# A change to a kernel

A Trainium2 kernel in raw Bass. Each change is traced through the code before it is run; then its result is given, and at the end why.

## The inputs

From the reference program:

~~~python
D_MODEL = 1024
BATCH = 1
SEQ = 512
DEPTH = 1
CHUNK = 64
D_MIX = D_MODEL
D_A = D_MIX // 2
D_B = D_MIX - D_A
H_A = 8
DH_A = D_A // H_A
H_B = 8
DH_B = D_B // H_B
SGU_BLOCK = 128
Q_BLOCK = 128
D_FF = 2816
N_SUB = 3
OFF_Z_A = 0
OFF_Q = 2 * D_A
OFF_K = OFF_Q + D_B
OFF_V = OFF_K + D_B
OFF_F = OFF_V + D_B
N_IN = OFF_F + H_B
EPS = 1e-6
NEG_INF = -1e30
_first_inputs = first_inputs
_narrow_inputs = first_inputs
D_MIX_2 = D_MODEL
D_RWKV = D_MIX_2 // 2
D_CONV = D_MIX_2 - D_RWKV
HEAD_SIZE = 64
N_HEADS = D_RWKV // HEAD_SIZE
LORA_W = 64
LORA_A = 64
LORA_G = 128
CONV_WIDTH = 31
D_SHIFT = 3 * D_RWKV + LORA_W + LORA_A + LORA_G
D_IN = D_SHIFT + 2 * D_CONV
RMS_EPS = 1e-6
GN_EPS = 64e-5
LN_EPS = 1e-5
DECAY_SCALE = math.exp(-0.5)
_first_inputs_2 = second_inputs
_narrow_inputs_2 = second_inputs
DEPTH_3 = 2
ROPE_THETA = 10000.0
A_HEADS = D_MODEL // 128
A_HEAD_DIM = 64
D_A_3 = A_HEADS * A_HEAD_DIM
IDX_HEADS = 8
IDX_DIM = 32
TOPK_MAX = 256
B_HEADS = D_MODEL // 256
def setup_inputs(seed=0):
    out = dict(first_inputs(seed))
    for name, value in second_inputs(seed + 1).items():
        if name != "x":
            out[name + "_2"] = value
    for name, value in third_inputs(seed + 2).items():
        if name != "x":
            out[name + "_3"] = value
    return out
def setup_inputs(seed=0):
    import zlib
    import numpy as np
    out = dict(_drawn_inputs(seed))
    spreads = {}
    factors = {'ffn1_norm_post_2': 2.754,
     'g_mix_3': 8.0,
     'lam_q1_3': 8.0,
     'lam_k1_3': 8.0,
     'lam_q2_3': 8.0,
     'lam_k2_3': 8.0,
     'g_subln_3': 25.296,
     'g_ffn_3': 8.0,
     'g_final_3': 8.881}
    for name, (base, spread) in spreads.items():
        noise = np.random.default_rng([zlib.crc32(name.encode()), seed]).standard_normal(out[name].shape)
        drawn = base * np.exp(spread * noise) if base else spread * noise
        out[name] = jnp.asarray(drawn.astype(out[name].dtype))
    for name, factor in factors.items():
        out[name] = (out[name] * factor).astype(out[name].dtype)
    return out
~~~

## The kernel

This version passes the check below. Parts that the changes do not touch are left out, as marked.

~~~python
from contextlib import ExitStack
import numpy as np
import concourse.bass as bass
from concourse import mybir
F32 = mybir.dt.float32
F32R = mybir.dt.float32r
BF16 = mybir.dt.bfloat16
ACT = mybir.ActivationFunctionType
ALU = mybir.AluOpType
AX = mybir.AxisListType.X
P = 128
S = 512
D = 1024
KD = D // P
FF = 2816
KF = FF // P
# ... lines 17 to 25 left out
ORDER = [4, 5, 6, 7, 0, 1, 2, 3]
# ... lines 27 to 33 left out
    def add(self, name, k=1):
        self.n[name] = self.n.get(name, 0) + k
        return self.n[name]
class Chain:
    def __init__(self, eng, sem):
        self.eng, self.sem, self.n = eng, sem, 0
# ... lines 40 to 52 left out
    return dict(kind="ffn", name=name, pre=pre, shift=shift, post=post,
                units=[(name + "_gu", KF), (name + "_down", DOWN)])
def mix_sub(kind, name, pre, shift, post, layer=0):
# ... lines 56 to 61 left out
    return dict(kind=kind, name=name, pre=pre, shift=shift, post=post, layer=layer,
                units=units + [(name + "_out", 4)])
# ... lines 64 to 76 left out
def build_program(nc, T, plan):
    n_w = len(stream(plan))
    ctx = ExitStack()
    def sb(name, shape, dt=F32):
        return ctx.enter_context(nc.sbuf_tensor(name, shape, dt))
    with ctx:
        X = sb("X", [P, KD, S])
        RAW = sb("RAW", [P, 2, UNIT])
        WH = sb("WH", [P, 2, UNIT], F32R)
        WL = sb("WL", [P, 2, UNIT], F32R)
        A = sb("A", [P, KF, S])
        R = sb("R", [P, S])
        R0 = sb("R0", [P, S])
        V = sb("V", [P, S])
        with nc.sbuf_tensor("DECAY", [P, S], F32R) as DECAY:
            pass
        SG = sb("SG", [P, 2, S])
        ONES = sb("ONES", [P, P])
        PV = sb("PV", [P, T["pv"].shape[1]])
        CV = sb("CV", [P, VECTORS * KD])
        CN = sb("CN", [P, T["cn"].shape[1]])
        sb("LINE", [P, 8])
        E = sb("E", [P, 16, S])
        with nc.sbuf_tensor("HH", [P, KD, S], F32R) as HH, nc.sbuf_tensor("HL", [P, KD, S], F32R) as HL, \
             nc.sbuf_tensor("AH", [P, 2, 2, S], F32R) as AH, nc.sbuf_tensor("AL", [P, 2, 2, S], F32R) as AL:
            pass
        G = sb("G", [P, 24, S])
        Y, SQ = A[:, 0:KD, :], A[:, KD:2 * KD, :]
        PS = [ctx.enter_context(nc.psum_tensor(f"PS{b}", [P, S], F32)) for b in range(8)]
        cols, cn = T["cols"], T["cncols"]
        sems = {}
        def sem(name):
            if name not in sems:
                sems[name] = ctx.enter_context(nc.semaphore(name))
            return sems[name]
        def col(name, m, n=1):
            for what, at in (("shift", 0), ("pre", KD), ("post", 2 * KD)):
                if name.startswith(what) and name[len(what):].isdigit():
                    c = int(name[len(what):]) * 3 * KD + at + m
                    return CV[:, c:c + n]
            return PV[:, cols[name] + m:cols[name] + m + n]
# ... lines 118 to 125 left out
        w_hi, w_lo, w_used = sem("w_hi"), sem("w_lo"), sem("w_used")
        ada_used, cv_read, cv_ready, sc_ready = sem("ada_used"), sem("cv_read"), sem("cv_ready"), sem("sc_ready")
        params = sem("params")
        sq_added = sem("sq_added")
        sq_done, stat_done, ln_done = sem("sq_done"), sem("stat_done"), sem("ln_done")
        r0_done, r_done = sem("r0_done"), sem("r_done")
# ... lines 132 to 137 stand in the diff
        def ada_raw(a):
            n = a % ADA_SLOTS
            return (G if ADA_FIRST > a >= ADA_SLOTS else E)[:, 4 * n:4 * n + 4, :].rearrange("p a b -> p (a b)")
        def ada_unit(a):
# ... lines 142 to 148 left out
        def out_wait(eng, t, sub, j):
            if sub["kind"] == "ffn":
                if j < KD - 1:
                    eng.wait_ge(out_done, t("out") + j + 1)
                else:
                    eng.wait_ge(w_used, t("w"))
            elif j % 2 == 0:
                eng.wait_ge(out_done, t("out") + j // 2 + 1)
            else:
# ... lines 158 to 163 stand in the diff
        P_AT = [0, 128, 384, 768]
        K_AT = [0, 512, 1024, 896]
        STAT_AT = {3: (0, 1), 2: (2, 3), 0: (4, 5), 1: (6, 7)}
        PART_STATS = [slice(0, 2), slice(2, 6), slice(6, 8)]
# ... lines 168 to 178 left out
        def two_halves(x):
            flat = x.rearrange("p a s -> p (a s)")
            return [flat[:, 0:5 * S // 2], flat[:, 5 * S // 2:5 * S]]
# ... lines 182 to 209 left out
        def pe_attention(pe, t, pairs, before_scores=lambda n: None, before_turns=lambda: None, beside={}, add=None,
# ... lines 211 to 223 left out
            def scores(n, part):
# ... lines 225 to 229 left out
                if g >= 1:
                    pe.wait_ge(exp_done, 3 * (g - 1) + part + 1)
# ... lines 232 to 302 left out
        def act_attention(act, t, pairs, beside={}, between=lambda n: None, after_scores=lambda n: None):
            g0, e0 = t("pairs"), t("turns_done")
            slots, turns, last_turn = turn_plan(pairs, beside)
            def exps(n, part):
# ... lines 307 to 309 left out
                act.wait_ge(neg_ready, 3 * g + part + 1)
# ... lines 311 to 321 left out
            def copy_turned(n, k):
# ... lines 323 to 332 left out
                nc.scalar.activation(to, src, ACT.Copy).then_inc(pt_evac, 1)
# ... lines 334 to 346 left out
        def dve_attention(dve, t, pairs, chain, beside={}, between=lambda n: None, meanwhile=lambda n: None):
            g0 = t("pairs")
            slots, turns, _ = turn_plan(pairs, beside)
            def maxima(n, part):
# ... lines 351 to 353 left out
                dve.wait_ge(scores_done, 3 * g + part + 1)
# ... lines 355 to 359 left out
                nc.vector.tensor_scalar(ATT[:, g % 2, 1, PART_STATS[part]], ATT[:, g % 2, 0, PART_STATS[part]], -pair["scale"],
                                        None, ALU.mult).then_inc(neg_ready, 1)
            def weigh(n, part):
# ... lines 363 to 365 left out
                dve.wait_ge(exp_done, 3 * g + part + 1)
# ... lines 367 to 408 left out
        def pe_token_unit(pe, t, h, w, u, banks, free=lambda i: None, order=range(NT)):
            h["unit_arrives"](w + u)
            wh, wl = (x[:, (w + u) % 2, :].rearrange("p (k c) -> p k c", k=4) for x in (WH, WL))
# ... lines 412 to 420 left out
            last.then_inc(w_used, 1)
            if u == 1:
                t.add("tokens", TOKEN_BLOCKS)
        def act_token_blocks(act, t, used, evacuate, order=range(NT)):
            tokens = t.add("tokens", TOKEN_BLOCKS) - TOKEN_BLOCKS
            for n, i in enumerate(order):
                if n < TOKEN_BLOCKS:
                    act.wait_ge(token_done, tokens + n + 1)
                else:
                    act.wait_ge(w_used, used)
# ... lines 431 to 438 left out
        K_ORDER = {"mix1": [2, 3, 0, 1, 4, 5, 6, 7], "mix3": [2, 4, 0, 1, 5, 6, 7, 3]}
# ... lines 440 to 453 left out
        def pool_mix1(pool):
            if plan["ada"]:
                pool.wait_ge(ada_used, ADA)
            pool.wait_ge(w_used, M1_START)
            pool.wait_ge(hl_done, M1_HL)
            pool.dma_start(WT1, T["sgu_w"]).then_inc(m1_loads, 16)
            for x, name in ((LNG, "ln_g"), (LNB, "ln_b"), (SGB, "sgu_b")):
                pool.dma_start(x, T[name]).then_inc(m1_loads, 16)
        def pe_mix1(pe, t, sub, h):
# ... lines 463 to 465 left out
            wh, wl = h["blocks"](w)
            for k in range(KD):
                pe.wait_ge(hl_done, t("hl") - KD + k + 1)
                last = h["mm3"](PS[0][:], wh[:, k, :], wl[:, k, :], HH[:, k, :], HL[:, k, :], k == 0, k == KD - 1)
            last.then_inc(w_used, 1)
# ... lines 471 to 484 left out
            for what in "uvqka":
# ... lines 486 to 491 left out
                else:
                    for u in range(2):
                        h["unit_arrives"](at + u)
                        banks = [pe_bank(pe, t, j + 2 * u + c) for c in range(2)]
# ... lines 496 to 505 left out
            pe_attention(pe, t, pairs_fox(), before_turns=lambda: pe.wait_ge(r_done, t("norms")), before_attend=sums_before)
            h["norm"](4, bank=PS[1], part=(2, 3))
            t.add("w", 11)
        def act_mix1(act, t, sub, h):
            w, split, chain = t("w"), h["split"], h["chain"]
            def done(n):
                act.wait_ge(w_used, w + n + 1)
# ... lines 513 to 527 left out
            for n in (5, 6):
                done(n)
                for c in range(2):
                    m = 2 * (n - 5) + c
                    nc.scalar.activation(Q1[:, m, :], PS[(9 + m) % 8][:], ACT.Copy, scale=0.125).then_inc(proj_evac, 1)
                split(w + n + 2)
                if n == 5:
# ... lines 535 to 537 left out
                    nc.scalar.activation(ST1[:, :, 8], ST1[:, :, 8], ACT.Exp, scale=-0.5).then_inc(ln_r0, 1)
                    chain(nc.scalar.activation(F2, F2, ACT.Exp, scale=-1.0))
                    nc.scalar.activation(F2, F2, ACT.Ln, bias=1.0).then_inc(lf_done, 1)
            for n in (7, 8):
                done(n)
                for c in range(2):
                    m = 2 * (n - 7) + c
                    nc.scalar.activation(K1[:, m, :], PS[(13 + m) % 8][:], ACT.Copy).then_inc(proj_evac, 1)
# ... lines 546 to 548 left out
            for m in range(4):
                act.wait_ge(ya_ready, m + 1)
                nc.scalar.activation(SQ[:, m, :], YA1[:, m, :], ACT.Square).then_inc(sq_done, 1)
            act_token_blocks(act, t, w + 11, lambda i: nc.scalar.activation(
                VA1[:, i, :], PS[(17 + i) % 8][:], ACT.Copy).then_inc(proj_evac, 1), (3, 0, 1, 2))
# ... lines 554 to 556 left out
            def square(m):
                act.wait_ge(pv_evac, m + 1)
                nc.scalar.activation(SQ[:, m, :], YB1[:, m, :], ACT.Square).then_inc(sq_done, 1)
# ... lines 560 to 565 left out
        def dve_mix1(dve, t, sub, h):
# ... lines 567 to 571 left out
            base = t("proj")
            for i in range(NT):
                dve.wait_ge(proj_evac, base + 6 + i)
# ... lines 575 to 605 left out
            nc.vector.tensor_tensor(NCR[96:104, :], NC1, NCR[0:8, :].bitcast(F32), ALU.subtract).then_inc(nc_ready, 1)
# ... lines 607 to 618 left out
            lo = h["low"](Y, order=K_ORDER["mix1"])
            def gated(n):
                if n == 0:
                    split(w + 12)
                if n in (0, 1):
                    for m in (2 * n, 2 * n + 1):
                        nc.vector.scalar_tensor_tensor(Y[:, m, :], YA1[:, m, :], col("gnorm_a", m), R[:], ALU.mult, ALU.mult)\
                            .then_inc(t_ready, 1)
                if n == 4:
                    lo(2)
                    lo(3)
# ... lines 630 to 697 left out
        def pair_dsa(m):
            return dict(two=True, q=lambda i: QA3[:, m, i * P:(i + 1) * P], k=lambda w: KA3[:, m, 0:w],
                        added=lambda x, i: [(IDB[:], MK3[:, SC_AT[i]:SC_AT[i] + (i + 1) * P] if i else MKB[:], 0)],
                        scale=0.125, v=lambda x, k: VA3[:, k, (2 * m + x) * 64:(2 * m + x + 1) * 64],
# ... lines 702 to 707 left out
        def pool_mix3(pool, name):
            w0, hl0 = starts[name]
            pool.wait_ge(hl_done, hl0)
            pool.wait_ge(w_used, w0)
            for to, n in zip(ROPE[64] + ROPE[32], ("cos64", "sin64", "cos32", "sin32")):
                pool.dma_start(to, T[n]).then_inc(m3_loads, 16)
# ... lines 714 to 723 left out
        def pe_mix3(pe, t, sub, h):
# ... lines 725 to 732 left out
            def aux(key):
                n = AUX3.index(key)
                if n >= 2:
                    kind, before = AUX3[n - 2]
# ... lines 737 to 750 left out
            def between(u):
# ... lines 752 to 763 left out
            wh, wl = h["blocks"](w)
            ps = bank(0)
            for k in range(KD):
                pe.wait_ge(hl_done, t("hl") - KD + k + 1)
# ... lines 768 to 771 left out
            last.then_inc(w_used, 1)
# ... lines 773 to 823 left out
        def act_mix3(act, t, sub, h):
            w, split, turns0, dots0 = t("w"), h["split"], t("turns"), t("dots")
            def read_dots(u, c):
                for i, hd in DOTS_AFTER.get((u, c), []):
# ... lines 828 to 831 left out
                    nc.scalar.activation(SG[:, n % 2, 0:(i + 1) * P], PS[BANK3["dots", (i, hd)]][:, 0:(i + 1) * P],
                                         ACT.Relu, scale=float(32 ** -0.5)).then_inc(dots_read, 1)
            def token_blocks(u):
                act_token_blocks(act, t, w + u + 1, lambda i: nc.scalar.activation(
                    TOKENS3[u][0][:, i, :], PS[bank3(PROJ3[u][i])][:], ACT.Copy).then_inc(proj_evac, 1))
            for u in range(U3 - 1):
# ... lines 838 to 843 left out
                act.wait_ge(w_used, w + u + 1)
# ... lines 845 to 867 left out
            def sub_square(j):
                act.wait_ge(pv_evac, g0 + j + 1)
                nc.scalar.activation(SQ[:, j, :], OB3[:, j, :], ACT.Square).then_inc(sub_squared, 1)
# ... lines 871 to 873 left out
            def beside_scores(n):
                if n == 7:
                    act.wait_ge(sub_read, t.add("sub_read"))
                    h["chain"](nc.scalar.activation(R0[:], V[:], ACT.Ln))
                    nc.scalar.activation(R0[:], R0[:], ACT.Exp, scale=-0.5).then_inc(sub_r0, 1)
# ... lines 879 to 894 left out
        def dve_mix3(dve, t, sub, h):
# ... lines 896 to 949 left out
            lo = h["low"](Y, order=K_ORDER["mix3"])
            def meanwhile(n):
# ... lines 952 to 954 left out
                if n == 7:
                    dve.wait_ge(sub_summed, t.add("sub"))
                    bank = turn_bank(t, turn_plan(PAIRS3, SUB_AT)[0], ("beside", 6, 0))
                    nc.vector.tensor_scalar(V[:], bank[:], 1.0 / P, None, ALU.mult).then_inc(sub_read, 1)
            def between(n):
# ... lines 960 to 963 left out
                if n == 7:
# ... lines 965 to 967 left out
                    nc.vector.scalar_tensor_tensor(R[:], R[:], 1.5, R0[:], ALU.add, ALU.mult).then_inc(sub_root, 1)
# ... lines 969 to 984 left out
        DECAY = float(np.exp(-0.5))
# ... lines 986 to 1067 left out
        def stepper(eng, name):
            order = {"pe": pe_steps, "act": act_steps, "dve": dve_steps}[name]
# ... lines 1070 to 1086 left out
        def pool_mix2(pool):
            w0, hl0 = starts["m2"]
            pool.wait_ge(hl_done, hl0)
            pool.wait_ge(w_used, w0)
            pool.dma_start(LU2, T["lora_up"]).then_inc(m2_loads, 16)
            pool.dma_start(GU2, T["g_up"]).then_inc(m2_loads, 16)
            pool.dma_start(LEVELS[:, 0:7 * CH], T["levels"]).then_inc(m2_loads, 16)
# ... lines 1094 to 1300 left out
        def act_mix2(act, t, sub, h):
# ... lines 1302 to 1305 left out
            for u in range(U2):
                act.wait_ge(w_used, w + u + 1)
                split(w + u + 2)
                if u < 4:
                    if u >= 2:
                        act.wait_ge(glu_done, u - 1)
                    ac(SG[:, u % 2, :], PS[(2 * u + 1) % 8][:], ACT.Sigmoid).then_inc(gate_done, 1)
                else:
                    for c in range(2):
# ... lines 1315 to 1317 left out
                        ac(RP2[:, q % 4, 1:], PS[(2 * u + c) % 8][:], ACT.Copy).then_inc(proj_evac, 1)
# ... lines 1319 to 1383 left out
            for m in range(4):
                after("dve", "c out", m)
                ac(Y[:, 4 + m, :], C2[:, m, :], ACT.Silu, bias=col("conv_ln_b", m)).then_inc(silu2, 1)
            act.wait_ge(silu2, 4)
            h["high"](Y, given=KD, ready=lambda m: m < 4 and after("dve", "out", m))
        def dve_mix2(dve, t, sub, h):
# ... lines 1390 to 1399 left out
            def shift(q):
# ... lines 1401 to 1404 left out
                v.scalar_tensor_tensor(dest, V[:], col("mu", q), now, ALU.mult, ALU.add).then_inc(shifted, 1)
                dve.wait_ge(shifted, q + 1)
            for u in range(U2):
                split(w + u + 2)
                if u < 4:
                    dve.wait_ge(gate_done, u + 1)
                    v.tensor_tensor(glu(u, TAPS - 1), PS[2 * u % 8][:], SG[:, u % 2, :], ALU.mult).then_inc(glu_done, 1)
# ... lines 1412 to 1459 left out
            raise_(v.tensor_tensor(R2, R2, CC2, ALU.mult), "scaled")
# ... lines 1461 to 1551 left out
            lo = h["low"](Y)
# ... lines 1553 to 1596 left out
        def _(sp):
            sp.dma_start(PV[:], T["pv"]).then_inc(params, 16)
            sp.dma_start(ONES[:], T["ones"]).then_inc(params, 16)
            if plan["ada"]:
                for a in range(ADA_FIRST):
                    sp.dma_start(ada_raw(a), T["ada"][a]).then_inc(first_loaded[a], 16)
                    if a == 1:
                        sp.dma_start(X[:], T["x"].rearrange("(m p) s -> p m s", p=P)).then_inc(x_loaded, 16)
            else:
                sp.dma_start(X[:], T["x"].rearrange("(m p) s -> p m s", p=P)).then_inc(x_loaded, 16)
            sp.dma_start(CN[:], T["cn"]).then_inc(cn_loaded, 16)
# ... lines 1608 to 1619 left out
            final = T["final_reads"]
            for m in range(KD):
                sp.wait_ge(t_ready if plan["final"] else x_done, final + (m + 1 if plan["final"] else KD))
                sp.dma_start(T["out"][m * P:(m + 1) * P, :], (Y if plan["final"] else X)[:, m, :]).then_inc(stored, 16)
            sp.wait_ge(stored, 16 * KD)
        @block.gpsimd
        def _(pool):
            if plan["ada"]:
                def load_ada(a, i=0):
                    pool.wait_ge(ada_used, a - ADA_SLOTS + 1 + i)
                    src = T["ada"][bass.ds(a + i, 1), :, :].rearrange("o p n -> (o p) n")
# ... lines 1631 to 1637 left out
        def _(pe):
            t = Tally()
            def mm3(out, wh, wl, xh, xl, start, stop):
                nc.tensor.matmul(out, wh, xh, start=start, stop=False)
                nc.tensor.matmul(out, wh, xl, start=False, stop=False)
                return nc.tensor.matmul(out, wl, xh, start=False, stop=stop)
            def blocks(w):
                return (WH[:, w % 2, :].rearrange("p (b c) -> p b c", c=P),
                        WL[:, w % 2, :].rearrange("p (b c) -> p b c", c=P))
            def unit_arrives(w, i=0):
                pe.wait_ge(w_hi, w + 1 + i)
                pe.wait_ge(w_lo, w + 1 + i)
            def project(w, banks, first=False, between=lambda c: None):
                wh, wl = blocks(w)
                def block(c, k):
                    return mm3(PS[banks[c]][:], wh[:, KD * c + k, :], wl[:, KD * c + k, :],
                               HH[:, k, :], HL[:, k, :], k == 0, k == KD - 1)
                if first:
                    for k in range(KD):
                        pe.wait_ge(hl_done, t("hl") - KD + k + 1)
                        block(0, k)
                        last = block(1, k)
                    last.then_inc(w_used, 1)
                    return
                for c in range(2):
                    for k in range(KD):
                        last = block(c, k)
                    if c == 1:
                        last.then_inc(w_used, 1)
                    between(c)
            def norm(n=KD, src=None, order=None, weights=None, bank=None, part=None):
                e = t("norms") if part and part[0] else t.add("norms")
                src = SQ if src is None else src
                bank = PS[4 + e % 2] if bank is None else bank
                for j in part or range(n):
                    pe.wait_ge(sq_done, t.add("sq"))
                    if j == 0 and e >= 2:
                        pe.wait_ge(r_done, e - 1)
                    m = order[j] if order else j
                    last = nc.tensor.matmul(bank[:], ONES[:] if weights is None else weights,
                                            src[:, m, :], start=j == 0, stop=j == n - 1)
                if j == n - 1:
                    last.then_inc(stat_done, 1)
            def norm_added():
                e = t.add("norms")
                t.add("sq", KD)
                pe.wait_ge(sq_added, t.add("added"))
                nc.tensor.matmul(PS[4 + e % 2][:], ONES[:], SQ[:, ORDER[0], :], start=True, stop=False)
                pe.wait_ge(sq_done, t("sq"))
                nc.tensor.matmul(PS[4 + e % 2][:], ONES[:], SQ[:, ORDER[-1], :], start=False, stop=True).then_inc(stat_done, 1)
            def keep_clock(n):
                for _ in range(n):
                    nc.tensor.matmul(PS[4 + (t("norms") + 1) % 2][:], ONES[:], CN[:, 0:S], start=True, stop=True)
            def ada(a, i=0):
                raw = ada_unit(a)
                for c in range(2):
# ... lines 1694 to 1697 left out
                            nc.tensor.matmul(out, raw[:, c, k, :], PV[:, cols["silu_c"] + k:cols["silu_c"] + k + 1],
                                             start=k == 0, stop=k == KD - 1)
                    else:
                        if a < ADA_FIRST or c == 0:
# ... lines 1702 to 1707 stand in the diff
                def gate_up(u, i=0):
                    unit_arrives(w + u, i)
                    if u >= 2:
                        pe.wait_ge(act_ready, base + u - 1 + i)
                    project(w + u, (2 * (u % 2), 2 * (u % 2) + 1), first=u == 0)
                    if with_ada and 2 <= u < KF - 4:
                        ada(ADA_FIRST + u - 2, i)
                    elif with_ada and u >= KF - 4:
# ... lines 1716 to 1722 stand in the diff
                        gate_up(u, i)
                for u in range(KF - 4, KF):
                    gate_up(u)
                w = t.add("w", KF)
                t.add("act_ready", KF)
                def down(u, i=0):
                    unit_arrives(w + u, i)
                    pe.wait_ge(ah_done, t("ah") + u + 1 + i)
                    pe.wait_ge(al_done, t("ah") + u + 1 + i)
                    wh, wl = blocks(w + u)
                    for m in ORDER:
                        if u == 0 and m == 0:
                            pe.wait_ge(act_ready, t("act_ready"))
# ... lines 1736 to 1739 left out
                        for k in range(2):
                            last = mm3(PS[m][:], wh[:, KD * k + m, :], wl[:, KD * k + m, :],
# ... lines 1742 to 1745 left out
                    last.then_inc(w_used, 1)
# ... lines 1747 to 1754 left out
            def out_projection(order):
                w = t("w")
                t.add("hl", KD)
                for u in range(4):
                    unit_arrives(w + u)
                    wh, wl = blocks(w + u)
# ... lines 1761 to 1763 left out
                    for c, k in pairs:
                        m = ORDER[2 * u + c]
                        if u == 0 and c == 0:
                            pe.wait_ge(hl_done, t("hl") - KD + order.index(k) + 1)
                        last = mm3(PS[m][:], wh[:, KD * c + k, :], wl[:, KD * c + k, :],
                                   HH[:, k, :], HL[:, k, :], k == order[0], k == order[-1])
                        if k == order[-1]:
                            last.then_inc(w_used if c else out_done, 1)
# ... lines 1772 to 1781 left out
            for s, sub in enumerate(plan["subs"]):
                if plan["ada"] and s == 0:
                    pe.wait_ge(cv_read, 1)
                if sub["kind"] == "ffn":
                    ffn(sub, s)
                else:
                    pe_mixers[sub["kind"]](pe, t, sub, dict(mm3=mm3, blocks=blocks, unit_arrives=unit_arrives,
                                                           project=project, norm=norm, keep_clock=keep_clock))
                    out_projection(K_ORDER.get(sub["kind"], list(range(KD))))
                if sub["post"]:
                    norm_added()
                    keep_clock(6)
                    t.add("y_evac", len(post_copies(s)))
                if plan["ada"] and s == 0:
                    pe.wait_ge(y_evac, t("y_evac"))
# ... lines 1797 to 1802 stand in the diff
                        keep_clock(3)
                        pe.wait_ge(r_done, t("norms"))
                        keep_clock(2)
        @block.scalar
        def _(act):
            t = Tally()
            chain = Chain(act, sem("act_chain"))
            def split(w, i=0):
                if w >= n_w:
                    return
                act.wait_ge(raw_loaded[w % 2], 16 * (w // 2 + 1) + 8 * i)
                if w >= 2:
                    act.wait_ge(w_used, w - 1 + i)
                nc.scalar.activation(WH[:, w % 2, :], RAW[:, w % 2, :], ACT.Copy).then_inc(w_hi, 1)
            def rsqrt(n=KD, bank=None):
                e = t.add("norms")
                act.wait_ge(stat_done, e)
                if e > 1:
                    act.wait_ge(r_done, e - 1)
                nc.scalar.activation(R0[:], (PS[4 + e % 2] if bank is None else bank)[:], ACT.Ln, bias=EPS_COL, scale=1.0 / (n * P)).then_inc(ln_done, 1)
                act.wait_ge(ln_done, e)
                nc.scalar.activation(R0[:], R0[:], ACT.Exp, scale=-0.5).then_inc(r0_done, 1)
            def norm_in(order):
                if t("norms"):
                    act.wait_ge(stat_done, t("norms"))
                for j, m in enumerate(order):
                    if t("x"):
# ... lines 1830 to 1835 stand in the diff
                for m in (order[x] for x in part):
                    ready(m)
                    if m >= given:
                        act.wait_ge(t_ready, t("t") - KD + m + 1)
                    if shift:
                        ins = nc.scalar.activation(HH[:, m, :], src[:, m, :], ACT.Identity, bias=col(shift, m))
                    else:
                        ins = nc.scalar.activation(HH[:, m, :], src[:, m, :], ACT.Copy)
# ... lines 1844 to 1854 stand in the diff
                for u in (0, 1):
                    silu(u)
                    split(w + u + 2)
                with act.Fori(0, KF - 4, 2) as i:
# ... lines 1859 to 1861 left out
                act.wait_ge(act_ready, base + 4)
                high_act(0)
                high_act(1)
                for u in (KF - 2, KF - 1):
                    silu(u)
                    split(w + u + 2)
                w = t.add("w", KF)
                t.add("act_ready", KF)
                act.wait_ge(act_ready, t("act_ready"))
                def after_down(u, i=0):
                    act.wait_ge(w_used, w + u + 1 + i)
# ... lines 1873 to 1878 left out
                act.wait_ge(w_used, w + DOWN - 1)
# ... lines 1880 to 1882 left out
            if plan["ada"]:
                sc = PV[:, cols["silu_c"]:cols["silu_c"] + KD]
                nc.scalar.activation(sc, PV[:, cols["c"]:cols["c"] + KD], ACT.Silu).then_inc(sc_ready, 1)
            nc.scalar.preload_act_table_set("natural_log_exp_and_others")
            act.wait_ge(x_loaded, 16)
            norm_in(range(KD))
# ... lines 1889 to 1895 stand in the diff
                    act_mixers[sub["kind"]](act, t, sub, dict(split=split, rsqrt=rsqrt, chain=chain, high=high))
                    w = t("w")
                    for u in range(3):
                        act.wait_ge(w_used, w + u + 1)
# ... lines 1900 to 1902 left out
                if sub["post"]:
                    act.wait_ge(stat_done, t("norms"))
                    for j, m in enumerate(ORDER):
                        out_wait(act, t, sub, j)
                        nc.scalar.activation(SQ[:, m, :], PS[m][:], ACT.Square).then_inc(sq_done, 1)
                    rsqrt()
                out_passed(t, sub)
                t.add("x", KD)
# ... lines 1911 to 1919 stand in the diff
            t = Tally()
            chain = Chain(dve, sem("dve_chain"))
            def split(w, i=0):
                if w >= n_w:
                    return
                dve.wait_ge(w_hi, w + 1 + i)
                nc.vector.tensor_tensor(WL[:, w % 2, :], RAW[:, w % 2, :], WH[:, w % 2, :].bitcast(F32),
                                        ALU.subtract).then_inc(w_lo, 1)
            def rsqrt(n=KD, bank=None):
                e = t.add("norms")
                dve.wait_ge(ln_done, e)
                chain(nc.vector.tensor_scalar(V[:], (PS[4 + e % 2] if bank is None else bank)[:], 1.0 / (n * P), EPS, ALU.mult, ALU.add))
                dve.wait_ge(r0_done, e)
                chain(nc.vector.tensor_tensor(R[:], R0[:], R0[:], ALU.mult))
                chain(nc.vector.scalar_tensor_tensor(R[:], R[:], -0.5, V[:], ALU.mult, ALU.mult))
                nc.vector.scalar_tensor_tensor(R[:], R[:], 1.5, R0[:], ALU.add, ALU.mult).then_inc(r_done, 1)
                dve.wait_ge(r_done, e)
            def low(src, shift=None, order=range(KD)):
                def one(m):
                    dve.wait_ge(hh_done, hh0 + list(order).index(m) + 1)
                    nc.vector.scalar_tensor_tensor(HL[:, m, :], src[:, m, :], col(shift, m) if shift else 0.0,
                                                   HH[:, m, :].bitcast(F32), ALU.add, ALU.subtract)\
# ... lines 1942 to 1947 stand in the diff
                lo = low(Y, shift) if gain != plan["final"] else None
                for m in range(KD):
                    nc.vector.scalar_tensor_tensor(Y[:, m, :], X[:, m, :], col(gain, m), R[:], ALU.mult, ALU.mult)\
                        .then_inc(t_ready, 1)
                    if lo and m >= 1:
                        lo(m - 1)
                if lo:
# ... lines 1955 to 1964 stand in the diff
                    nc.vector.tensor_tensor(AL[:, n % 2, :, :], A[:, bass.ds(2 * n + 2 * i, 2), :],
# ... lines 1966 to 1973 stand in the diff
                        for a in ADA_LATE[u - KF + 4]:
                            ada_sums(a)
                for u in (0, 1):
                    step(u)
                with dve.Fori(0, KF - 6, 4) as i:
                    for u in (2, 3, 4, 5):
                        step(u, i)
                for u in range(KF - 4, KF - 2):
# ... lines 1982 to 1984 left out
                for u in range(KF - 2, KF):
                    step(u)
                w = t.add("w", KF)
                t.add("silu", KF)
# ... lines 1989 to 2007 left out
            def add_squares(j):
                if j < 1:
                    return
                dve.wait_ge(sq_done, t("sq") + j + 1)
                first = SQ[:, ORDER[0], :]
                ins = nc.vector.tensor_tensor(first, first, SQ[:, ORDER[j], :], ALU.add)
                if j < KD - 2:
                    chain(ins)
                else:
                    ins.then_inc(sq_added, 1)
# ... lines 2018 to 2066 left out
            for s, sub in enumerate(plan["subs"]):
# ... lines 2068 to 2076 left out
                t.add("sq", KD if sub["kind"] == "mix1" else 0)
                more = plan["final"] or s + 1 < len(plan["subs"])
                if sub["post"]:
                    copied = post_copies(s)
                    for j, m in enumerate(ORDER[:-1]):
                        dve.wait_ge(sq_done, t("sq") + j + 1)
                        if m in copied:
                            nc.vector.tensor_copy(Y[:, m, :], PS[m][:]).then_inc(y_evac, 1)
                        add_squares(j)
                    t.add("sq", 2 * KD)
                    t.add("y_evac", len(copied))
                    rsqrt()
                    dve.wait_ge(y_evac, t("y_evac"))
                    def term(m):
                        y = Y[:, m, :] if m in copied else PS[m][:]
# ... lines 2092 to 2097 stand in the diff
                        nc.vector.tensor_tensor(X[:, m, :], X[:, m, :], SG[:, m % 2, :], ALU.add).then_inc(x_done, 1)
# ... lines 2099 to 2110 stand in the diff
                dve.wait_ge(x_done, t("x"))
                if plan["ada"] and s == 0:
                    dve.wait_ge(ada_used, ADA)
                    modulation(2 * (ADA - ADA_SLOTS), VECTORS * KD)
# ... lines 2115 to 2121 stand in the diff
                    norm_in(plan["final"], None)
def more_vectors(a, v):
    v["fox_b"] = np.concatenate([a["fox_b_f"][0], np.zeros(P - 8, np.float32)])
    v["gnorm_a"] = a["gnorm_a_g"][0]
# ... lines 2126 to 2135 left out
def constants():
    q, k = np.arange(P)[:, None], np.arange(P)[None]
    return {"ident": np.eye(P, dtype=np.float32),
            "pick": np.tile(np.eye(8, 8, dtype=np.float32), (16, 1)) * (np.arange(P) % 32 < 8)[:, None].astype(np.float32),
            "blocks": (q // 64 == k // 64).astype(np.float32),
# ... lines 2141 to 2143 left out
def more_arrays(a, plan):
# ... lines 2145 to 2147 left out
    kinds = [s["kind"] for s in plan["subs"]]
# ... lines 2149 to 2188 left out
def matrices(a):
    f, w = {}, a["w_in"][0]
    for i in range(2):
# ... lines 2192 to 2200 left out
        for name, n in (("qa", 512), ("ka", 512), ("va", 512), ("iq", 256), ("ik", 32), ("iw", 8),
                        ("qb", 512), ("kb", 512), ("vb", 512)):
            part = w3[:, at:at + n]
# ... lines 2204 to 2209 left out
            else:
                lay = token_units if name in ("va", "vb") else channel_units
                part = halves_met(part) if name in ("qa", "ka", "qb", "kb") else part
# ... lines 2213 to 2247 left out
def laid_out(a, plan):
# ... lines 2249 to 2259 left out
    cn = np.ascontiguousarray(np.concatenate(list(c.values()), axis=1))
    f = matrices(a)
    w = np.concatenate([f[name]() for sub in plan["subs"] for name, _ in sub["units"]])
    arrays = {"w": w, "pv": pv, "cn": cn, "ones": np.ones((P, P), np.float32),
              "x": np.ascontiguousarray(a["x"][0].T)}
# ... lines 2265 to 2268 left out
def launch_parts(a, plan, nc):
    arrays, cols, cncols = laid_out(a, plan)
    T = {n: nc.dram_tensor("in_" + n, x.shape, mybir.dt.from_np(x.dtype), kind="ExternalInput").ap()
         for n, x in arrays.items()}
    T["out"] = nc.dram_tensor("out_x", (D, S), F32, kind="ExternalOutput").ap()
# ... lines 2274 to 2280 stand in the diff
    from concourse import bacc
    from concourse.bass_utils import run_bass_kernel_spmd
    a = {n: np.asarray(x) for n, x in inputs.items()}
    nc = bacc.Bacc("TRN2", target_bir_lowering=False, num_devices=1)
    arrays = launch_parts(a, whole_plan(), nc)
    r = run_bass_kernel_spmd(nc, [arrays], core_ids=[0])
    return np.ascontiguousarray(r.results[0]["out_x"].T)[None]
~~~

## The check

Each version is built for the chip and then run in the instruction-level simulator with its race detector on. The run must end, and the outputs must be finite and agree with the reference within bounds. A version can fail by a data race, a semaphore race, a deadlock, NaN or inf, wrong values, a read of memory that it has not written, or a refusal by the build. The simulator fills memory that was never written with NaN and refuses most reads of bytes that still belong to an earlier tile.

## Change 1, to the kernel above

~~~diff
--- before.py
+++ after.py
@@ -132,6 +132,7 @@
         y_evac, x_done, t_ready = sem("y_evac"), sem("x_done"), sem("t_ready")
         hh_done, hl_done, out_done = sem("hh_done"), sem("hl_done"), sem("out_done")
         silu_done, act_ready = sem("silu_done"), sem("act_ready")
+        gate_scaled, up_scaled = sem("gate_scaled"), sem("up_scaled")
         ah_done, al_done = sem("ah_done"), sem("al_done")
         stored = sem("stored")
         N_PARAMS = 2 * 16
@@ -158,6 +159,10 @@
                 eng.wait_ge(w_used, t("w") - 3 + j // 2)
         def post_copies(s):
             return (4, 5, 6) if plan["ada"] and s == 0 else (4, 5)
+        def deferred(s):
+            return 0 < s < len(plan["subs"]) and plan["subs"][s]["kind"] == "ffn" and plan["subs"][s]["shift"] is None
+        def entry_order(s):
+            return list(range(KD)) if plan["subs"][s - 1]["post"] else ORDER
         def out_passed(t, sub):
             t.add("out", KD - 1 if sub["kind"] == "ffn" else KD // 2)
         PARTS = [(3,), (2, 0), (1,)]
@@ -1702,6 +1707,22 @@
                             pe.wait_ge(ada_summed, a + 1 + i)
                         last = nc.tensor.matmul(out, raw[:, c, 0, :], ONES[:, 0:1], start=True, stop=True)
                 last.then_inc(ada_used, 1)
+            def entry(w, s):
+                unit_arrives(w)
+                wh, wl = blocks(w)
+                post = plan["subs"][s - 1]["post"]
+                pe.wait_ge(x_done, KD * (s - 1) + (2 if post else 6))
+                for n, k in enumerate(entry_order(s)):
+                    pe.wait_ge(hl_done, t("hl") - KD + n + 1)
+                    for c in range(2):
+                        last = mm3(PS[c][:], wh[:, KD * c + k, :], wl[:, KD * c + k, :], HH[:, k, :], HL[:, k, :],
+                                   n == 0, n == KD - 1)
+                    if n == KD - 1:
+                        last.then_inc(w_used, 1)
+                    if post:
+                        norm(part=(n,))
+                if not post:
+                    norm_added()
             def ffn(sub, s):
                 w, base = t("w"), t("act_ready")
                 with_ada = plan["ada"] and s == 0
@@ -1716,7 +1737,10 @@
                         for a in ADA_LATE[u - KF + 4]:
                             ada(a - 2)
                 t.add("hl", KD)
-                gate_up(0)
+                if deferred(s):
+                    entry(w, s)
+                else:
+                    gate_up(0)
                 gate_up(1)
                 with pe.Fori(0, KF - 6, 4) as i:
                     for u in (2, 3, 4, 5):
@@ -1797,6 +1821,8 @@
                     pe.wait_ge(sq_done, t("sq"))
                     for a in range(ADA - ADA_SLOTS, ADA):
                         ada(a)
+                if deferred(s + 1):
+                    continue
                 if plan["final"] or s + 1 < len(plan["subs"]):
                     norm() if sub["post"] else norm_added()
                     if s + 1 < len(plan["subs"]):
@@ -1830,6 +1856,13 @@
                         act.wait_ge(x_done, t("x") - KD + j + 1)
                     nc.scalar.activation(SQ[:, m, :], X[:, m, :], ACT.Square).then_inc(sq_done, 1)
                 rsqrt()
+            def enter(s):
+                act.wait_ge(stat_done, t("norms"))
+                for n, m in enumerate(entry_order(s)):
+                    act.wait_ge(x_done, t("x") - KD + n + 1)
+                    nc.scalar.activation(HH[:, m, :], X[:, m, :], ACT.Copy, scale=col(plan["subs"][s]["pre"], m)).then_inc(hh_done, 1)
+                    nc.scalar.activation(SQ[:, m, :], X[:, m, :], ACT.Square).then_inc(sq_done, 1)
+                rsqrt()
             def high(src, shift=None, given=0, ready=lambda m: None, order=range(KD), part=range(KD)):
                 if part[0] == 0:
                     t.add("t", KD - given)
@@ -1844,11 +1877,15 @@
                     ins.then_inc(hh_done, 1)
             def ffn(sub, s):
                 w, base = t("w"), t("act_ready")
+                scaled = t.add("scaled", KF) - KF if deferred(s) else 0
                 def silu(u, i=0):
+                    if deferred(s):
+                        act.wait_ge(gate_scaled, scaled + u + 1 + i)
                     act.wait_ge(w_used, w + u + 1 + i)
                     if u >= 2:
                         act.wait_ge(act_ready, base + u - 1 + i)
-                    nc.scalar.activation(SG[:, u % 2, :], PS[2 * (u % 2)][:], ACT.Silu).then_inc(silu_done, 1)
+                    gate = V if deferred(s) else PS[2 * (u % 2)]
+                    nc.scalar.activation(SG[:, u % 2, :], gate[:], ACT.Silu).then_inc(silu_done, 1)
                 def high_act(n, i=0):
                     nc.scalar.activation(AH[:, n % 2, :, :], A[:, bass.ds(2 * n + 2 * i, 2), :], ACT.Copy)\
                         .then_inc(ah_done, 1)
@@ -1889,7 +1926,8 @@
             split(0)
             split(1)
             for s, sub in enumerate(plan["subs"]):
-                high(Y, sub["shift"])
+                if not deferred(s):
+                    high(Y, sub["shift"])
                 if sub["kind"] == "ffn":
                     ffn(sub, s)
                 else:
@@ -1911,9 +1949,9 @@
                 if plan["final"] or s + 1 < len(plan["subs"]):
                     if sub["post"]:
                         split(t("w") + 1)
-                        norm_in(range(KD))
+                        enter(s + 1) if deferred(s + 1) else norm_in(range(KD))
                     else:
-                        norm_in(ORDER)
+                        enter(s + 1) if deferred(s + 1) else norm_in(ORDER)
                         split(t("w") + 1)
         @block.vector
         def _(dve):
@@ -1942,6 +1980,15 @@
                         .then_inc(hl_done, 1)
                 hh0 = t.add("hh", KD) - KD
                 return one
+            def enter(s):
+                order = entry_order(s)
+                hh0 = t.add("hh", KD) - KD
+                def one(n):
+                    m = order[n]
+                    dve.wait_ge(hh_done, hh0 + n + 1)
+                    nc.vector.scalar_tensor_tensor(HL[:, m, :], X[:, m, :], col(plan["subs"][s]["pre"], m),
+                                                   HH[:, m, :].bitcast(F32), ALU.mult, ALU.subtract).then_inc(hl_done, 1)
+                return one
             def norm_in(gain, shift, summed=False):
                 if not summed:
                     rsqrt()
@@ -1955,10 +2002,20 @@
                     lo(KD - 1)
             def ffn(sub, s):
                 w, base = t("w"), t("silu")
+                scaled = t.add("scaled", KF) - KF if deferred(s) else 0
+                def scale(u, i=0):
+                    dve.wait_ge(w_used, w + u + 1 + i)
+                    nc.vector.tensor_tensor(V[:], PS[2 * (u % 2)][:], R[:], ALU.mult).then_inc(gate_scaled, 1)
+                    if u:
+                        dve.wait_ge(act_ready, base + u + i)
+                    nc.vector.tensor_tensor(R0[:], PS[2 * (u % 2) + 1][:], R[:], ALU.mult).then_inc(up_scaled, 1)
                 def gated(u, i=0):
                     dve.wait_ge(silu_done, base + u + 1 + i)
+                    if deferred(s):
+                        dve.wait_ge(up_scaled, scaled + u + 1 + i)
+                    up = R0 if deferred(s) else PS[2 * (u % 2) + 1]
                     nc.vector.tensor_tensor(A[:, bass.ds(u + i, 1), :].rearrange("p o s -> p (o s)"),
-                                            SG[:, u % 2, :], PS[2 * (u % 2) + 1][:], ALU.mult)\
+                                            SG[:, u % 2, :], up[:], ALU.mult)\
                         .then_inc(act_ready, 1)
                 def low_act(n, i=0):
                     dve.wait_ge(ah_done, t("ah") + n + 1 + i)
@@ -1966,8 +2023,13 @@
                                             AH[:, n % 2, :, :].bitcast(F32), ALU.subtract).then_inc(al_done, 1)
                 with_ada = plan["ada"] and s == 0
                 def step(u, i=0):
-                    gated(u, i)
-                    split(w + u + 2, i)
+                    if deferred(s):
+                        scale(u, i)
+                        split(w + u + 2, i)
+                        gated(u, i)
+                    else:
+                        gated(u, i)
+                        split(w + u + 2, i)
                     if with_ada and u < KF - 4:
                         ada_sums(ADA_FIRST + u, i)
                     elif with_ada:
@@ -2092,6 +2154,7 @@
                         return chain.mark(nc.vector.scalar_tensor_tensor(
                             SG[:, m % 2, :], y, col(sub["post"], m), R[:], ALU.mult, ALU.mult))
                     ready = term(0)
+                    lo = enter(s + 1) if deferred(s + 1) else None
                     for m in range(KD):
                         following = term(m + 1) if m + 1 < KD else None
                         chain.until(ready)
@@ -2099,12 +2162,22 @@
                         if m + 1 < KD:
                             dve.wait_ge(x_done, t("x") - KD + m + 1)
                         ready = following
+                        if lo and m >= 1:
+                            lo(m - 1)
+                    if lo:
+                        lo(KD - 1)
                 else:
+                    lo = enter(s + 1) if deferred(s + 1) else None
                     for j, m in enumerate(ORDER):
                         out_wait(dve, t, sub, j)
                         nc.vector.tensor_tensor(X[:, m, :], X[:, m, :], PS[m][:], ALU.add).then_inc(x_done, 1)
+                        if lo and j >= 1:
+                            lo(j - 1)
                         if more:
-                            add_squares(j - 1)
+                            add_squares(j - 2 if lo else j - 1)
+                    if lo:
+                        lo(KD - 1)
+                        add_squares(KD - 2)
                     if more:
                         t.add("sq", KD)
                 out_passed(t, sub)
@@ -2115,7 +2188,10 @@
                 if s + 1 < len(plan["subs"]):
                     if sub["post"]:
                         split(t("w") + 1)
-                    norm_in(plan["subs"][s + 1]["pre"], plan["subs"][s + 1]["shift"])
+                    if deferred(s + 1):
+                        rsqrt()
+                    else:
+                        norm_in(plan["subs"][s + 1]["pre"], plan["subs"][s + 1]["shift"])
                     if not sub["post"]:
                         split(t("w") + 1)
                 elif plan["final"]:
@@ -2274,7 +2350,8 @@
     kinds = [s["kind"] for s in plan["subs"]]
     n = len(kinds)
     T["cols"], T["cncols"] = cols, cncols
-    T["final_reads"] = KD * (n + kinds.count("mix1")) if plan["final"] else KD * (n - 1)
+    whole = sum(k == "mix1" or k != "ffn" or sub["shift"] is not None for k, sub in zip(kinds, plan["subs"]))
+    T["final_reads"] = KD * (whole + kinds.count("mix1")) if plan["final"] else KD * (n - 1)
     build_program(nc, T, plan)
     return {"in_" + n: x for n, x in arrays.items()}
 def kernel(**inputs):
~~~

### Trace

1. The diff in order.
- Semaphores `gate_scaled` and `up_scaled` are added.
- `deferred(s)` picks ffn subs with s > 0 and no shift. `entry_order(s)` is 0..7 after a post sub, else ORDER = 4,5,6,7,0,1,2,3.
- PE `entry` writes PS[0] and PS[1] from HH/HL and the statistic into PS[4 + e % 2]. It replaces `gate_up(0)`, and the norm at the end of the previous sub is skipped.
- ACT `enter` writes HH[:, m] and SQ[:, m] from X, increments `hh_done` and `sq_done`, and replaces `norm_in`. `high(Y, ...)` is skipped.
- ACT `silu` reads V after `gate_scaled`.
- DVE `enter` writes HL[:, m] and increments `hl_done`, inside the X-update loops.
- DVE `scale` writes V and R0 from PSUM times R. `gated` reads R0. The order in `step` changes.
- DVE runs only `rsqrt()` before a deferred sub.
- `final_reads` counts only subs that still write Y.

2. Is the arithmetic unchanged? The old operand was X·gain·R and the new one is X·gain, with R[token] applied to gate and up afterwards. R varies along the free (token) axis and is equal on all partitions, since ONES sums over them. It therefore commutes with the contraction, and `scale` multiplies PS by R[:] elementwise. The product is the same up to rounding. Closed.

3. V and R0 in the ffn, u = 0, 1, 5, 21.
- `scale(0)` waits `w_used` w+1, writes V and R0. ACT waits `gate_scaled` scaled+1 and reads V. `gated(0)` waits `silu_done` base+1 and `up_scaled` scaled+1.
- `scale(1)` rewrites V after DVE has waited `silu_done` base+1, so the read of V is over. R0 is rewritten after `dve.wait_ge(act_ready, base + u + i)` = base+1, so `gated(0)` is over.
- u = 5 and u = 21 repeat this with base+5 and base+21.
- PS[2·(u%2)] is refilled by `gate_up(u+2)` only after `act_ready` base+u+1. `gated(u)` comes after both scales by its waits, the gate one through `silu_done`. Closed.
- R is ready through `dve.wait_ge(r_done, e)` at the end of `rsqrt`, which also puts the rsqrt reads of V and R0 behind it.

4. PSUM after a post sub. `entry` waits x_done for KD·(s-1)+2. X[0] and X[1] consumed SG terms whose sources were PS[0] and PS[1], so both banks are free. ACT's squares of those banks precede `stat_done` and hence R. The statistic goes to PS[4 + e % 2] with e ≥ 2. PS[4] and PS[5] were copied to Y before `sq_added`, and `r_done` e-1 is waited. `norm(part=(0,))` adds one norm, later parts use `t("norms")`, and start is on j = 0, stop on j = 7. Closed.

5. PSUM after a non-post sub. x_done +6 covers ORDER[0..5] = 4,5,6,7,0,1, so PS[0], PS[1], PS[4], PS[5] have been read. `norm_added` then uses 4 or 5. Closed.

6. Can `entry` and `enter` wait on each other? In the non-post loop, DVE j = 0 updates X[4]. At j = 1 it updates X[5], then `lo(0)` waits `hh_done` hh0+1, which ACT gives after x_done +1. `lo(6)` waits hh0+7, needing x_done +7, given at j = 6. The final `lo(7)` needs +8, given at j = 7. `add_squares(j - 2)` trails ACT's square. PE needs hl_done n+1 in the same order. No printed cycle appears; DVE's splits around the out units are in lines left out.

7. `final_reads`: ACT's `high` and DVE's Y-writing `norm_in` are skipped exactly for deferred subs, and t_ready loses KD for each. `whole` drops the same subs if sub 0 has a shift. Lines with the plan are left out, and nothing printed contradicts it.

8. Who still reads HH and HL when `enter` starts writing them? Formerly HH was written by `high(Y, ...)`, after the new norm and thus after every X update. Now ACT writes `HH[:, m, :]` after x_done for one block only.
- After a post sub: ACT's square loop does `out_wait(act, t, sub, j)` for all eight j. At j = 7 a mixer waits w_used `t("w") - 3 + 3`, the last unit. All reads of HH are over. Closed.
- After an ffn without post: `down` reads AH/AL rather than HH, but the next question is the mixer.

9. A mixer without post followed by a deferred ffn. `out_projection` reads `HH[:, k, :], HL[:, k, :]` for all eight k for each m = ORDER[2u+c], u = 0..3.
- Unit 0: m = 4, 5. Unit 1: 6, 7. Unit 2: 0, 1. Unit 3: 2, 3, again with all k.
- ACT after the mixer: `for u in range(3): act.wait_ge(w_used, w + u + 1)`, covering units 0, 1 and 2. The square loop with its `out_wait` is under `if sub["post"]`, so it does not run.
- Then `enter(s + 1)`: `stat_done, t("norms")` is an older norm, already met. x_done t("x")-8+1 is met once X[4] is updated, and the wait right before that update is `out_done` +1 from unit 0. ACT writes HH[:, 4, :].
- PE meanwhile executes unit 3, whose 48 matmuls read HH[:, 4, :] for m = 2 and m = 3. No wait stands between them.

10. Could a later wait cover it? `split(t("w") + 1)` does wait w_used for t("w"), the last out unit, but for a non-post sub it stands after `enter`. Before it, x_done +2 up to +6 come from units 0 to 2, so HH[:, 4], [5], [6], [7], [0], [1] can all be overwritten during unit 3. x_done +7 needs `out_done` of unit 3, and only x_done +8 implies that the unit has ended. Lines 1900-1902 are left out; the placement of that split indicates the final unit is not waited there.

11. The same on DVE: `lo(j - 1)` at j = 1 writes HL[:, 4, :] after `out_wait` for j = 1 (unit 0 done) and hh_done. HL[:, 4] is an operand of unit 3 as well. DVE's wait for the last unit comes at j = 7, after `lo(0)` to `lo(5)` have been issued. This is a second unordered write.

12. Does the plan hold such a pair? The plan lines are left out. The third model has `g_mix_3`, `g_ffn_3` and no post gain among the names shown, and `K_ORDER` has "mix3". The change itself writes non-post branches in `entry_order` and `entry`, and calls `enter` in the non-post branches of ACT and DVE. A non-post mix3 followed by an unshifted ffn is the natural reading, twice with DEPTH_3 = 2.

13. Weighing. Scaling, banks, tallies and the loop counts close. The unordered writes of HH (ACT) and HL (DVE) against PE's last out unit do not. No semaphore orders them, so the race detector should meet them at the first mix3 to ffn boundary, before any output is compared. Stale or new X·gain values in unit 3 would also spoil X[2] and X[3], but that comes second. The forecast is a data race.

Verdict before the run: it fails with a data race (chance of passing: 8 in 100).

### Result

The version failed with a data race.

~~~text
RaceCondition: Single-core race (core 0)
WRITE(HH) without proper synchronization with prior op READ(HH) which is PE instruction #11459, but this WRITE is only synchronized with PE instructions through #11429.
Prior Instruction I-9596 :  PE Matmult out=[dt.float32@PS3_set:[[512, 128], [1, 512]]] in=[dt.float32r@HH_set+2048:[[4096, 128], [1, 512]], dt.float32r@WL_set+3584:[[4096, 128], [1, 128]]] start_tensor_calc=False stop_tensor_calc=False tile_size=(128, 128) tile_position=(0, 0) 
Current Instruction I-14510 : ACT Activation wait:S[x_done]>=49 out=[dt.float32r@HH_set+2048:[[4096, 128], [1, 512]]] in=[dt.float32@X_set+2048:[[4096, 128], [1, 512]], 0, dt.float32@PV_set+197:[[422, 128], [1, 1]], 0] func=ActivationFunctionType.Copy  update:S[hh_done]++1
~~~

## Trying a fix

Step 9 found it: `HH_set+2048` is block 4, read into `PS3` with `WL_set+3584` by unit 3 of `out_projection`, and the ACT write waits only for `x_done` 49. `enter` has to wait for that unit; through `hh_done` this also covers step 11's HL writes.

~~~diff
--- before.py
+++ after.py
@@ -1858,4 +1858,5 @@
                 rsqrt()
             def enter(s):
+                act.wait_ge(w_used, t("w"))
                 act.wait_ge(stat_done, t("norms"))
                 for n, m in enumerate(entry_order(s)):
~~~

The last unit's `w_used` follows its reads of HH and HL, and DVE writes HL only after `hh_done`, so both writes become ordered. The new risk is a deadlock: DVE now stalls at `lo(0)` until unit 3 ends. Its weight split most likely stands before the loop, in left-out lines. The count matches `out_wait` at j = 7. A second hidden fault remains possible, but a pass is likelier. Chance of passing: 85 in 100.

The patched version passed the check.

The pass confirms that the added `w_used` wait orders the HH and HL writes; the patched version was not run on a chip. The cause's "waits only for `x_done` 49" is too narrow: ACT had also waited for `w_used` of units 0 to 2. The split's place was a guess at left-out lines. The patch cures the fault and gives up the overlap of `enter`, squares included, with unit 3. DVE's X updates from j = 2 on, which stand behind `lo(0)`, now wait for that unit too, though neither they nor the squares write HH or HL.

## Why change 1 failed

The rule, from the Trainium skill's overview, is that engines run independently and only semaphores order them. The kernel before the change was protected: `high(Y, ...)` followed `t_ready`, which came after all X updates, including DVE's `w_used` wait at j = 7. Change 1 left no wait for the last unit before the first seven HH writes of `enter` and the first six HL writes, so a chip could feed new values into unit 3. No run shows that harm.

The trace in hindsight. The forecast was right and the cause is the real one: steps 9 and 10 decided it.

Step 9 is false in "whose 48 matmuls read HH[:, 4, :]". Unit 3 has 2·8·3 = 48 matmuls in all. Four of them read HH[:, 4, :] and two read HL[:, 4, :].

Step 12 guessed the plan from left-out lines. The message settles that sub 7, counted from 0, is deferred and follows a sub without post. It does not name that preceding sub's kind, though the gap of 30 fits mix3's k order. Step 10's final sentence and step 7 also rested on left-out lines; the pass supports step 7's count.

Step 11's HL write is a real second fault by the code, not named by the message. Step 13 is wrong in "Stale": the old values in HH and HL are the ones that unit 3 has to read, and only new ones would spoil X[2] and X[3].

To carry over. When a change writes an operand buffer earlier, block by block as results arrive, check that the waits before each write, taken together and through other engines, also cover every earlier read of the bytes it overwrites: here every output block reads all the k blocks, so no finished output but the last shows that they are free.
